# A change to a kernel

A Trainium2 kernel in raw Bass for eight cores. Each change is traced through the code before it is run; then its result is given, and at the end why.

## The inputs

From the reference program:

~~~python
D_MODEL = 2048
BATCH = 4
SEQ = 2048
DEPTH = 1
DEC_BATCH = 128
DEC_SEQ = 8
CHUNK = 128
A_WIDTH = 1024
A_GROUPS = 4
A_GROUP_DIM = A_WIDTH // A_GROUPS
B_WIDTH = 1024
CONV_W = 3
N_MEM = 256
X_HEADS = 4
X_HEAD_DIM = D_MODEL // X_HEADS
D_FF = 4 * D_MODEL
EPS = 1e-6
IN_WIDTHS = (A_WIDTH, A_WIDTH, B_WIDTH, B_WIDTH, B_WIDTH, D_MODEL, D_MODEL)
IN_WIDTH = sum(IN_WIDTHS)
IN_SPLITS = tuple(int(s) for s in np.cumsum(IN_WIDTHS)[:-1])
def setup_inputs(seed: int = 0) -> dict:
    key = jax.random.key(seed)
    ks = jax.random.split(key, 32)
    f32 = jnp.float32
    def nrm(k, shape, scale=1.0):
        return jax.random.normal(k, shape, f32) * scale
    def gain(k, shape):
        return 1.0 + 0.1 * jax.random.normal(k, shape, f32)
    return {
        "x_prompt": nrm(ks[0], (BATCH, SEQ, D_MODEL)),
        "x_sample": nrm(ks[1], (DEC_BATCH, DEC_SEQ, D_MODEL)),
        "state_conv": nrm(ks[2], (DEPTH, DEC_BATCH, CONV_W - 1, B_WIDTH)),
        "cache_mem_k": nrm(ks[3], (DEPTH, DEC_BATCH, N_MEM, X_HEADS, X_HEAD_DIM)),
        "cache_mem_v": nrm(ks[4], (DEPTH, DEC_BATCH, N_MEM, X_HEADS, X_HEAD_DIM)),
        "mem_prompt": nrm(ks[5], (BATCH, N_MEM, D_MODEL)),
        "norm_mix_g": gain(ks[6], (DEPTH, D_MODEL)),
        "w_in": nrm(ks[7], (DEPTH, D_MODEL, IN_WIDTH), D_MODEL ** -0.5),
        "ln_v_g": gain(ks[8], (DEPTH, A_WIDTH)),
        "ln_v_b": nrm(ks[9], (DEPTH, A_WIDTH), 0.02),
        "w_spatial": nrm(ks[10], (DEPTH, A_GROUPS, CHUNK, CHUNK), CHUNK ** -0.5),
        "b_spatial": gain(ks[11], (DEPTH, A_GROUPS, CHUNK)),
        "conv_w": nrm(ks[12], (DEPTH, CONV_W, B_WIDTH), CONV_W ** -0.5),
        "w_branch_a": nrm(ks[13], (DEPTH, A_WIDTH, D_MODEL), A_WIDTH ** -0.5),
        "w_branch_b": nrm(ks[14], (DEPTH, B_WIDTH, D_MODEL), B_WIDTH ** -0.5),
        "w_mix_out": nrm(ks[15], (DEPTH, D_MODEL, D_MODEL), D_MODEL ** -0.5),
        "norm_x_g": gain(ks[16], (DEPTH, D_MODEL)),
        "norm_mem_g": gain(ks[17], (DEPTH, D_MODEL)),
        "w_q": nrm(ks[18], (DEPTH, D_MODEL, D_MODEL), D_MODEL ** -0.5),
        "w_k": nrm(ks[19], (DEPTH, D_MODEL, D_MODEL), D_MODEL ** -0.5),
        "w_v": nrm(ks[20], (DEPTH, D_MODEL, D_MODEL), D_MODEL ** -0.5),
        "w_x_out": nrm(ks[21], (DEPTH, D_MODEL, D_MODEL), D_MODEL ** -0.5),
        "norm_mlp_g": gain(ks[22], (DEPTH, D_MODEL)),
        "w_up": nrm(ks[23], (DEPTH, D_MODEL, D_FF), D_MODEL ** -0.5),
        "w_down": nrm(ks[24], (DEPTH, D_FF, D_MODEL), D_FF ** -0.5),
        "norm_final_g": gain(ks[25], (D_MODEL,)),
    }
~~~

## The kernel

This version passes the check below. Parts that the changes do not touch are left out, as marked.

~~~python
import numpy as np
from contextlib import ExitStack
import concourse.bass as bass
import concourse.mybir as mybir
# ... lines 5 to 10 stand in the diff
NCORES = 8
P = 128
D = 2048
KC = 16
NPR = 1024
NSM = 128
TO = NPR + NSM
TX = TO + 2
NT = 3
NW = TO // NT
AW = 1024
EPS = 1e-6
# ... lines 23 to 34 stand in the diff
    o = [("x", k) for k in range(KC)]
    for s in range(3):
        for ti in range(9):
# ... lines 38 to 45 left out
            if (s, ti) == (2, 7):
                o.append(("mb",))
    for n in CXBU:
        c = int(n[2])
# ... lines 50 to 58 stand in the diff
        if k:
            o.append(("st", 1, k - 1))
# ... lines 61 to 95 left out
    for fg in range(4):
        if fg:
            o += [("up", fg, j) for j in range(KC)]
        for m in range(8):
            for i in PRODS:
# ... lines 101 to 107 stand in the diff
    for s in range(3):
        for ti in range(9):
# ... lines 110 to 119 left out
    for c in range(8):
        o += [(n, c) for n in ("cs", "t0", "t0s", "pl", "pss")]
        if c:
            o += [("Vb", c - 1, 0), ("Vo", c - 1), ("Vb", c - 1, 1)]
# ... lines 124 to 130 stand in the diff
    o += [("stc", 0)] + [("ex", 0, t) for t in range(8)]
    for h in range(1, 4):
# ... lines 133 to 143 left out
    for fg in range(4):
# ... lines 145 to 147 left out
def dve_order():
# ... lines 149 to 156 left out
    for n in CXBU:
        c = int(n[2])
        if n[:2] == "cx":
# ... lines 160 to 164 left out
            else:
# ... lines 166 to 176 stand in the diff
        o += [("mx", 0, p), ("nm", 0, p)]
# ... lines 178 to 198 left out
    for fg in range(4):
        for c in range(8):
            if c == 7:
                o += [("wp", fg, 0), ("w1", fg, 0)]
            o.append(("ur", fg, 2 * c))
# ... lines 204 to 218 stand in the diff
    for n in CXBU:
# ... lines 220 to 222 left out
        else:
            o.append((("bu", c), "w_bu", c, ("U", c)))
# ... lines 225 to 233 stand in the diff
        o += [(("q", h, i), "w_q", 2 * h + i, ("q", h, 2 * i + 1)) for i in range(2)]
        o += [(("xo", h - 1, i), "w_xo", 2 * (h - 1) + i, ("xo", h - 1, 8 * i + 7)) for i in range(2)]
    o += [(("xo", 3, i), "w_xo", 6 + i, ("xs", 1)) for i in range(2)]
    for fg in range(4):
# ... lines 238 to 240 left out
def set_units():
    o = []
    for u in pe_order():
# ... lines 244 to 248 left out
        elif n == "B":
# ... lines 250 to 257 stand in the diff
            o.append((u, "dve", ("r1", u[1])))
# ... lines 259 to 268 left out
        elif n == "up":
# ... lines 270 to 276 stand in the diff
        return nc.dram_tensor(name, list(shape), F32, kind="ExternalOutput").ap()
# ... lines 278 to 293 left out
    mk_o = dout("mk", [P, KC, P])
# ... lines 295 to 298 left out
    PE = {n: i + 1 for i, n in enumerate(pe_order())}
    ACT = {n: i + 1 for i, n in enumerate(act_order())}
    DVE = {n: i + 1 for i, n in enumerate(dve_order())}
# ... lines 302 to 308 stand in the diff
    def slab_before(i):
        return max(j for j in range(i) if slab_slot[j] == slab_slot[i])
# ... lines 311 to 319 left out
    kv_units = [("k", 0, b) for b in range(16)]
# ... lines 321 to 325 left out
    with es:
        def sb(name, shape, dt=F32):
            return es.enter_context(nc.sbuf_tensor(name, list(shape), dt))
        def pst(name, shape, dt=F32):
            return es.enter_context(nc.psum_tensor(name, list(shape), dt))
        BIG = sb("BIG", [P, 16 * TX // 2 + 16 * TO // 2])
        X = BIG[:, 0:8 * TX].bitcast(BF16).rearrange("p (k t) -> p k t", k=KC)
        Y = BIG[:, 8 * TX:8 * TX + 8 * TO].bitcast(BF16).rearrange("p (k t) -> p k t", k=KC)
        R = BIG[:, 0:16 * TO].rearrange("p (k t) -> p k t", k=KC)
        Mr = sb("M", [P, 8 * TO])
        vraw = Mr[:, :].rearrange("p (i n) -> p i n", i=9)
        Mb = Mr[:, :].bitcast(BF16)
        M = Mb.rearrange("p (k t) -> p k t", k=KC)
        H = M
# ... lines 340 to 345 left out
        Zr = sb("Z", [P, 8 * TO])
# ... lines 347 to 349 left out
        lng = Zr[:, 3204:4228]
        lnb = Zr[:, 4228:5252]
        pbuf = Zr[:, 5252:5252 + 1026]
        samp = Zr[:, 6278:6438].rearrange("p (b t) -> p b t", t=10)
# ... lines 354 to 360 stand in the diff
        KT = Ur[:, 0:2048].bitcast(BF16).rearrange("p (k m) -> p k m", k=KC)
        Vb = Ur[:, 2048:4096].bitcast(BF16).rearrange("p (a d) -> p a d", a=2)
        HS = UW[:, 0:12 * TH].bitcast(BF16).rearrange("p (c q t) -> p c q t", c=8, q=3)
        tu = UW[:, 12 * TH:12 * TH + TO]
        sqsm = Ur[:, 2 * TO:2 * TO + 1024].bitcast(BF16).rearrange("p (k t) -> p k t", k=KC)
        wbuf = sb("wbuf", [P, NB, SLAB], BF16)
        S = UW[:, 4096:6404]
# ... lines 368 to 370 left out
        dg = S[:, 1156:1156 + TO].rearrange("p (i t) -> p i t", i=9)
        sqz = Zr[:, 0:2 * TO].bitcast(BF16).rearrange("p (a t) -> p a t", a=4)
        dgz = Zr[:, 2 * TO:3 * TO].rearrange("p (i t) -> p i t", i=9)
        ss = Zr[:, 3 * TO:3 * TO + 9]
# ... lines 375 to 388 stand in the diff
        triu_b = pns[:, 0:P]
        ident_f = sb("ident_f", [P, P])
        ident_b = sb("ident_b", [P, P], BF16)
        ones_f = sb("ones_f", [P, P])
        ones_b = sb("ones_b", [P, 2], BF16)
        gn = sb("gn", [P, 5, KC])
# ... lines 395 to 398 left out
        rt = st[:, 1:11]
# ... lines 400 to 409 left out
        PS = pst("PS", [P, 8, 512])
        acc = [PS[:, 0:3, :], PS[:, 3:6, :]]
        mb = [PS[:, 6, :], PS[:, 7, :]]
        pair = {n: PS[:, b:b + 2, 0:TQ] for n, b in (("b", 4), ("c", 2), ("a", 0), ("d", 6))}
        st3 = PS[:, 7, 300:309]
# ... lines 415 to 418 left out
        pe_unit, act_op, dve_op = sem("pe_unit"), sem("act_op"), sem("dve_op")
# ... lines 420 to 422 left out
        w_in = [sem("w_in%d" % b) for b in range(NB)]
# ... lines 424 to 426 left out
        kst_out = sem("kst_out")
        chunkv_out, conv_out, y_out = sem("chunkv_out"), sem("conv_out"), sem("y_out")
        block = es.enter_context(nc.Block())
        def t3(ap):
            return ap.rearrange("p (a t) -> p a t", a=NT)
        def q2(ap):
            return ap.rearrange("p (a t) -> p a t", a=2)
        def twice(ap):
# ... lines 435 to 440 stand in the diff
            return slice(0, 512) if s == 0 else slice(256 + 256 * s, 512 + 256 * s)
        def acc_of(u):
            return acc[set_at[u] % 2]
# ... lines 444 to 446 left out
        def _(e):
# ... lines 448 to 462 left out
            e.dma_start(out=chunkv_o[:, :], in_=vraw[:, 8, :]).then_inc(chunkv_out, 16)
            for s in range(8):
                e.wait_ge(act_op, ACT["Vo", s])
                e.dma_start(out=mv_o[:, s * 256:(s + 1) * 256], in_=kst).then_inc(kst_out, 16)
            e.wait_ge(act_op, ACT["pss", 7])
            e.dma_start(out=convp_o[:, :, :], in_=pl[:, :, :]).then_inc(conv_out, 16)
# ... lines 469 to 484 stand in the diff
            e.wait_ge(chunkv_out, 16)
            e.wait_ge(kst_out, 16 * 16)
        @block.gpsimd
        def _(e):
            for i in range(4):
                if i >= 2:
                    e.wait_ge(dve_op, DVE["X", 3 * i - 5])
                e.dma_start(out=wbuf[:, i // 2, (i % 2) * 2048:(i % 2) * 2048 + 2048],
                            in_=W["w_vx"][i // 2, :, (i % 2) * 2048:(i % 2) * 2048 + 2048]).then_inc(v_in[i], 16)
            e.wait_ge(dve_op, DVE["X", 8])
            loads = []
            for i, (name, w, row, last) in enumerate(slabs):
# ... lines 497 to 505 stand in the diff
                    e.wait_ge(pe_unit, need)
                if what == "w" and i == NB:
# ... lines 508 to 512 left out
                else:
                    _, h, b = kv_units[i]
                    src = ck if what == "k" else cv
# ... lines 516 to 519 left out
        def _(e):
            def slab(name, nk=KC):
                i = slab_at[name]
                e.wait_ge(w_in[slab_slot[i]], slab_in(i))
                return wbuf[:, slab_slot[i], :].rearrange("p (k n) -> p k n", k=nk)
            def take_set(u):
                n = set_at[u]
                if n >= 2:
                    _, eng, op = sets[n - 2]
                    if eng == "act":
                        e.wait_ge(act_op, ACT[op])
                    else:
                        e.wait_ge(dve_op, DVE[op])
                else:
                    e.wait_ge(act_op, ACT["vs", 2, 8])
                return acc[n % 2]
            def linear(a, wb, col, src, k0=0, ks=range(KC), nk=KC, halo=False):
                for k in ks:
                    for t in range(NT):
                        w = NW + 2 if halo and t == NT - 1 else NW
                        m = e.matmul(a[:, t, 0:w], lhsT=wb[:, k0 + k, col:col + P],
                                     rhs=src[:, k0 + k, t * NW:t * NW + w], start=(k == 0), stop=(k == nk - 1))
                return m
# ... lines 543 to 548 left out
            for u in pe_order():
# ... lines 550 to 588 left out
                elif kind in ("B", "U"):
                    a = take_set(u)
                    wb = slab(("bu", u[1]))
# ... lines 592 to 595 left out
                elif kind == "Z":
# ... lines 597 to 599 left out
                    e.wait_ge(act_op, ACT["Vb", c, 1])
                    for ti in range(8):
# ... lines 602 to 612 stand in the diff
                        e.wait_ge(dve_op, DVE["ya", 7])
                    linear(a, wb, (u[1] % 2) * P, Y, 0 if kind == "BA" else 8, range(8), 8).then_inc(pe_unit, 1)
# ... lines 615 to 625 left out
                elif kind == "mb":
                    e.wait_ge(dve_op, DVE["mdg",])
                    e.wait_ge(act_op, ACT["rbc", 0, 2])
                    e.matmul(mb[0][:, 0:256], lhsT=ones_f[:, :], rhs=mdg.rearrange("p i m -> p (i m)"), start=True,
                             stop=True).then_inc(pe_unit, 1)
                elif kind == "K":
                    n = u[1]
# ... lines 633 to 638 stand in the diff
                        m = e.matmul(mb[n % 2][:, 0:256], lhsT=wb[:, k, (n % 2) * P:(n % 2 + 1) * P], rhs=mnT[:, k, :],
                                     start=(k == 0), stop=(k == KC - 1))
                    m.then_inc(pe_unit, 1)
                elif kind == "V":
                    s, mt = u[1], u[2]
                    wb = slab(("V", s))
# ... lines 645 to 828 left out
                elif kind == "dm":
# ... lines 830 to 840 left out
                    elif i == 5:
# ... lines 842 to 845 left out
                        wt, out, first = ws[:, 0:8, :], pair["c"], True
                        rhs = [M[:, 8 + c, TH:TO] for c in range(8)]
                    elif i == 1:
                        if m:
                            e.wait_ge(dve_op, DVE["d7", fg, m - 1])
                        wt, out, first = ws[:, 16:24, :], pair["a"], True
                        rhs = [HS[:, c, 2, :] for c in range(8)]
                    elif i == 4:
                        e.wait_ge(dve_op, DVE["d2", fg, m])
                        wt, out, first = raw[:, 8:16, :], pair["b"], False
                        rhs = [M[:, 8 + c, 0:TH] for c in range(8)]
                    elif i == 3:
                        e.wait_ge(dve_op, DVE["d5", fg, m])
                        wt, out, first = raw[:, 0:8, :], pair["c"], False
# ... lines 860 to 868 stand in the diff
                            e.wait_ge(act_op, ACT["rbc", 2, 2])
                        wt, out, first = raw[:, 24:32, :], pair["d"], True
                        rhs = [HS[:, c, 0, :] for c in range(8)]
                    for c in range(8):
# ... lines 873 to 878 left out
                        for hf in range(2):
                            mm = e.matmul(out[:, hf, :], lhsT=wt[:, c, :], rhs=rhs[c][:, hf * TQ:(hf + 1) * TQ],
                                          start=(first and c == 0), stop=(c == 7), skip_group_check=True)
                    mm.then_inc(pe_unit, 1)
                elif kind == "st3":
                    m = u[1]
                    e.wait_ge(act_op, ACT["sq", 3, 2 * m + 1])
                    e.wait_ge(dve_op, DVE["ss", m - 1] if m else DVE["d6", 3, 0])
                    if m == 7:
                        e.wait_ge(dve_op, DVE["d6", 3, 7])
                    for k in (2 * m, 2 * m + 1):
                        for t in range(9):
                            mm = e.matmul(st3[:, t:t + 1], lhsT=sqz[:, k % 4, t * P:(t + 1) * P], rhs=ones_b[:, 0:1],
# ... lines 892 to 903 stand in the diff
                kind = u[0]
# ... lines 905 to 1001 left out
                elif kind == "mrs":
                    e.wait_ge(pe_unit, PE["ms", 3])
                    e.activation(out=mrt, in_=mb[1][:, 0:2], func=AF.Sqrt, scale=1.0 / D, bias=epsc).then_inc(act_op, 1)
                elif kind == "mbc":
                    e.wait_ge(pe_unit, PE["mb",])
                    e.copy(out=rbm, in_=mb[0][:, 0:256]).then_inc(act_op, 1)
# ... lines 1008 to 1015 stand in the diff
                    e.activation(out=Vb[:, mt, s * 256:(s + 1) * 256], in_=mb[mt][:, 0:256], func=AF.Copy,
# ... lines 1017 to 1057 left out
        def _(e):
            for u in dve_order():
# ... lines 1060 to 1083 left out
                elif kind == "rc":
# ... lines 1085 to 1087 left out
                    e.reciprocal(out=rt[:, 0:w], in_=rt[:, 0:w]).then_inc(dve_op, 1)
                elif kind == "dg":
# ... lines 1090 to 1096 stand in the diff
                                    op0=ALU.mult).then_inc(dve_op, 1)
                elif kind == "rr":
                    e.wait_ge(act_op, ACT["rbc", 0, 2])
                    e.tensor_tensor(out=rr, in0=rbc[:, :], in1=rbc[:, :], op=ALU.mult).then_inc(dve_op, 1)
# ... lines 1101 to 1248 left out
                    e.tensor_tensor(out=t3(Y[:, c, :]), in0=acc_of(("U", c))[:, :, 0:NW], in1=t3(tz),
                                    op=ALU.mult).then_inc(dve_op, 1)
                elif kind == "mn":
                    q = u[1]
                    e.wait_ge(mem_in, 16)
# ... lines 1254 to 1271 stand in the diff
                    src = ("BA" if h == 0 else "BB", j)
                    e.wait_ge(pe_unit, PE[src])
                    e.wait_ge(act_op, ACT["sg", j, h])
                    e.tensor_tensor(out=t3(G[:, q, :]), in0=acc_of(src)[:, :, 0:NW], in1=t3(G[:, q, :]),
                                    op=ALU.mult).then_inc(dve_op, 1)
                elif kind == "mm":
# ... lines 1278 to 1283 stand in the diff
                elif kind == "mrc":
                    e.wait_ge(act_op, ACT["mrs",])
                    e.reciprocal(out=mrt, in_=mrt).then_inc(dve_op, 1)
                elif kind == "mdg":
                    e.wait_ge(dve_op, DVE["mrc",])
                    e.wait_ge(pe_unit, PE["rb", 0, 2])
                    e.tensor_tensor(out=mdg, in0=ident_f[:, :].unsqueeze(1).to_broadcast([P, 2, P]),
                                    in1=mrt.unsqueeze(2).to_broadcast([P, 2, P]), op=ALU.mult).then_inc(dve_op, 1)
                elif kind == "Kb":
                    n = u[1]
                    e.wait_ge(pe_unit, PE["K", n])
# ... lines 1295 to 1303 stand in the diff
                    src = ("mix", k) if kind == "r1" else u
                    if kind == "r1":
                        e.wait_ge(xr_in[k], 16)
                    e.wait_ge(pe_unit, PE[src])
# ... lines 1308 to 1411 left out
                elif kind in ("h1", "h2", "h3", "h4"):
# ... lines 1413 to 1422 left out
                    elif kind == "h3":
                        e.wait_ge(dve_op, DVE["h2", fg, c])
                        e.tensor_tensor(out=lo[:, TH:TO], in0=lo[:, TH:TO], in1=hi[:, TH:TO],
                                        op=ALU.subtract).then_inc(dve_op, 1)
                    else:
                        e.tensor_tensor(out=hi[:, 0:TH], in0=hi[:, 0:TH], in1=lo[:, 0:TH], op=ALU.subtract).then_inc(
                            dve_op, 1)
                elif kind in ("d1", "d2", "d3", "d4", "d5", "d6", "d7"):
# ... lines 1431 to 1437 stand in the diff
                        e.tensor_tensor(out=diag, in0=diag, in1=twice(pair["b" if i == 2 else "c"]),
                                        op=ALU.subtract).then_inc(dve_op, 1)
                    elif i in (4, 3):
                        o = r[:, :, 0 if i == 4 else 1, :, :]
                        e.tensor_tensor(out=o, in0=twice(pair["b" if i == 4 else "c"]), in1=o, op=ALU.add).then_inc(
# ... lines 1443 to 1446 left out
                elif kind == "ss":
                    m = u[1]
                    e.wait_ge(pe_unit, PE["st3", m])
                    if m == 0:
                        e.tensor_copy(out=ss, in_=st3).then_inc(dve_op, 1)
# ... lines 1452 to 1460 stand in the diff
    return nc
# ... lines 1462 to 1466 left out
def _slabs(w, ncol=256):
    rows, cols = w.shape
    return np.ascontiguousarray(w.reshape(rows // P, P, cols // ncol, ncol).transpose(2, 1, 0, 3)).reshape(
        cols // ncol, P, -1)
def _make_in_maps(x_prompt, x_sample, state_conv, cache_mem_k, cache_mem_v, mem_prompt,
# ... lines 1472 to 1475 left out
    A = lambda a: np.ascontiguousarray(np.asarray(a, dtype=f))
# ... lines 1477 to 1479 left out
        return np.asarray(gv, dtype=f).reshape(KC, P).T
# ... lines 1481 to 1484 left out
    ws = np.asarray(w_spatial[0], dtype=f)
# ... lines 1486 to 1492 left out
    wi = A(w_in[0])
    def cols(off, n=AW):
        return wi[:, off:off + n].reshape(D, n // P, P)
    def pair(a, b):
        return np.concatenate([a, b], axis=2).reshape(D, -1)
    wa, wb = A(w_branch_a[0]), A(w_branch_b[0])
    w_xo = A(w_x_out[0]).reshape(4, 4, P, 2, 1024).transpose(0, 3, 2, 1, 4)
# ... lines 1500 to 1511 stand in the diff
    in_maps = []
    for c in range(NCORES):
        b, half = c // 2, c % 2
        x = np.zeros((TX, D), dtype=f)
# ... lines 1516 to 1543 left out
        b, half = c // 2, c % 2
# ... lines 1545 to 1560 left out
~~~

## The check

Each version is built for the chip and then run in the instruction-level simulator with its race detector on. The run must end, and the outputs must be finite and agree with the reference within bounds. A version can fail by a data race, a semaphore race, a deadlock, NaN or inf, wrong values, a read of memory that it has not written, or a refusal by the build. The simulator fills memory that was never written with NaN and refuses most reads of bytes that still belong to an earlier tile.

## Change 1, to the kernel above

~~~diff
--- before.py
+++ after.py
@@ -5,6 +5,7 @@
 from concourse.bass_utils import run_bass_kernel_spmd
 F32 = mybir.dt.float32
 BF16 = mybir.dt.bfloat16
+I32 = mybir.dt.int32
 AF = mybir.ActivationFunctionType
 ALU = mybir.AluOpType
 AX = mybir.AxisListType
@@ -23,12 +24,13 @@
 OFF_U, OFF_V, OFF_B, OFF_C, OFF_XIN, OFF_GA, OFF_GB = 0, 1024, 2048, 3072, 4096, 5120, 7168
 SCALE = 512 ** -0.5
 NB = 3
-NKV = 7
+NKV = 11
 SLAB = 4096
 BLK = 1024
 TH = TO // 2
 TQ = TH // 2
 PRODS = (2, 5, 1, 4, 3, 7, 6)
+KFIRST = 6
 V_AFTER = {"cx1": 0, "bu0": 1, "bu1": 2, "bu2": 3, "bu3": 4, "bu4": 5, "bu5": 6, "bu6": 7}
 CXBU = ["cx0", "cx1"] + [n for c in range(6) for n in ("bu%d" % c, "cx%d" % (c + 2))] + ["bu6", "bu7"]
 def pe_order():
@@ -50,9 +52,12 @@
         o += [("C", c), ("I", c)] if n[:2] == "cx" else [("B", c), ("Z", c), ("U", c)]
         if n in V_AFTER:
             o += [("V", V_AFTER[n], 0), ("V", V_AFTER[n], 1)]
+    o += [("K", n) for n in range(2 * KFIRST)]
     for jj in range(8):
         j = 2 * jj
-        o += [("GA", j), ("GA", j + 1), ("GB", j), ("GB", j + 1), ("K", j), ("K", j + 1)]
+        o += [("gm", h, jj, i) for h in range(2) for i in PRODS]
+        if jj < 8 - KFIRST:
+            o += [("K", j + 2 * KFIRST), ("K", j + 2 * KFIRST + 1)]
         o += [("BA", j), ("BB", j), ("BA", j + 1), ("BB", j + 1)]
     for k in range(KC):
         o.append(("mix", k))
@@ -101,7 +106,7 @@
                 if i == 6 and fg == 3 and m:
                     o.append(("st3", m - 1))
                 o.append(("dm", fg, m, i))
-    o += [("st3", 7), ("rbf",)]
+    o += [("st3", 7)] + [("rbf", t) for t in range(NT)]
     return o
 def act_order():
     o = [("sq", 0, k) for k in range(KC)] + [("rs", 0)]
@@ -124,7 +129,7 @@
     o += [("Vb", 7, 0), ("Vo", 7), ("Vb", 7, 1)]
     for jj in range(8):
         j = 2 * jj
-        o += [("sg", j, 0), ("sg", j + 1, 0), ("sg", j, 1), ("sg", j + 1, 1)]
+        o += [("ge2", 0, jj), ("sg", j, 0), ("ge2", 1, jj), ("sg", j + 1, 0), ("sg", j, 1), ("sg", j + 1, 1)]
     for k in range(KC):
         o += [("sq", 1, k), ("xn", 1, k)]
     o.append(("rs", 1))
@@ -166,11 +171,29 @@
                 o += a + b
         else:
             o += [(m, c) for m in ("yb", "z01", "z2", "zr", "zs", "zrs", "ya")]
+    todo = [("rp", 0), ("rp", 1), ("rp", 2)] + [("xp2", k) for k in range(KC)]
+    todo += [(n, c) for c in range(8) for n in ("x1", "x5", "x2", "x3", "x4")]
+    todo[-8:-8] = [(n, 0, 0) for n in ("gwp", "gw1", "gw3", "gw4")]
+    step = -(-len(todo) // (2 * KFIRST - 1))
+    for n in range(2 * KFIRST):
+        if n:
+            o += [("Kb", n - 1), ("Ko", n - 1)]
+        o += todo[step * n:step * (n + 1)]
+    o += [("Kb", 2 * KFIRST - 1), ("Ko", 2 * KFIRST - 1)]
     for jj in range(8):
         j = 2 * jj
-        o += [("g", j, 0), ("g", j + 1, 0), ("g", j, 1), ("g", j + 1, 1)]
-        o += [("Kb", j), ("Ko", j), ("Kb", j + 1), ("Ko", j + 1)]
-        o += [("ma", j), ("mc", j), ("mm", j), ("ma", j + 1), ("mc", j + 1), ("mm", j + 1)]
+        o += [(n, 0, jj) for n in ("ge5", "gt1", "gt4", "g21")]
+        o += [("gwp", 1, jj), ("gw1", 1, jj)]
+        o += [(n, 0, jj) for n in ("gt3", "g12", "gt7", "n11")] + [("gw3", 1, jj), ("gw4", 1, jj)]
+        o += [(n, 0, jj) for n in ("gt6", "n22")]
+        o += [(n, 1, jj) for n in ("ge5", "gt1", "gt4", "g21", "gt3", "g12", "gt7", "n11", "gt6", "n22")]
+        if jj < 8 - KFIRST:
+            n = j + 2 * KFIRST
+            o += [("Kb", n), ("Ko", n), ("Kb", n + 1), ("Ko", n + 1)]
+        o += [("ma", j), ("mc", j), ("mm", j), ("ma", j + 1)]
+        if jj < 7:
+            o += [(n, 0, jj + 1) for n in ("gwp", "gw1", "gw3", "gw4")]
+        o += [("mc", j + 1), ("mm", j + 1)]
     o += [("r1", k) for k in range(KC)] + [("rc", 1)]
     o += [("qs",)] + [("q", 0, c) for c in range(4)]
     for p in range(4):
@@ -204,15 +227,18 @@
             if c:
                 o += [(n, fg, c - 1) for n in ("h1", "h2", "h3", "h4")]
             o.append(("ur", fg, 2 * c + 1))
+        o.append(("d2", fg, 0))
         o += [(n, fg, 7) for n in ("h1", "h2", "h3", "h4")]
         for m in range(8):
-            o += [(n, fg, m) for n in ("w3", "w4", "d2", "d5", "d1", "d4", "d3")]
+            o += [(n, fg, m) for n in (("w3", "w4", "d2", "d5") if m else ("d5", "w3", "w4"))]
+            o += [(n, fg, m) for n in ("d1", "d4", "d3")]
             if m < 7:
                 o += [("wp", fg, m + 1), ("w1", fg, m + 1)]
             o += [("d7", fg, m), ("d6", fg, m)]
             if fg == 3 and m:
                 o.append(("ss", m - 1))
-    o += [("ss", 7), ("rc", 3), ("dg", 3)] + [("y", k) for k in range(KC)]
+    o += [("ss", 7), ("rc", 3)] + [("dgt", t) for t in range(NT)] + [("yt", t) for t in range(NT)]
+    o += [("y", k) for k in range(1, KC)]
     return o
 def slab_order():
     o = [(("v", s), "w_vx", s, ("v", max(s - 1, 0), 8)) for s in range(4)]
@@ -225,9 +251,13 @@
         if n in V_AFTER:
             s = V_AFTER[n]
             o.append((("V", s), "w_v", s, ("V", s, 1)))
+    o += [(("K", s), "w_k", s, ("K", 2 * s + 1)) for s in range(KFIRST)]
     for jj in range(8):
-        o += [(("GA", jj), "w_ga", jj, ("GA", 2 * jj + 1)), (("GB", jj), "w_gb", jj, ("GB", 2 * jj + 1)),
-              (("K", jj), "w_k", jj, ("K", 2 * jj + 1)), (("AB", jj), "w_ab", jj, ("BB", 2 * jj + 1))]
+        o += [(("G", h, jj), ("w_ga", "w_gb")[h], jj, ("gm", h, jj, 6)) for h in range(2)]
+        if jj < 8 - KFIRST:
+            s = jj + KFIRST
+            o.append((("K", s), "w_k", s, ("K", 2 * s + 1)))
+        o.append((("AB", jj), "w_ab", jj, ("BB", 2 * jj + 1)))
     o += [(("mix", s), "w_mix", s, ("mix", 2 * s + 1)) for s in range(8)]
     o += [(("q", 0, i), "w_q", i, ("q", 0, 2 * i + 1)) for i in range(2)]
     for h in range(1, 4):
@@ -250,8 +280,6 @@
             o.append((u, "dve", ("yb", u[1])))
         elif n == "U":
             o.append((u, "dve", ("ya", u[1])))
-        elif n in ("GA", "GB"):
-            o.append((u, "dve", ("g", u[1], 0 if n == "GA" else 1)))
         elif n in ("BA", "BB"):
             o.append((u, "dve", ("ma" if n == "BA" else "mc", u[1])))
         elif n == "mix":
@@ -270,7 +298,7 @@
             o.append((u, "dve", ("ur", u[1], u[2])))
     return o
 def build_program():
-    nc = bass.Bass("TRN2", target_bir_lowering=False)
+    nc = bass.Bass("TRN2", target_bir_lowering=False, dynamic_dma_scratch_size=8192)
     def din(name, shape):
         return nc.dram_tensor(name, list(shape), F32, kind="ExternalInput").ap()
     def dout(name, shape):
@@ -302,7 +330,16 @@
     slabs = slab_order()
     slab_at = {s[0]: i for i, s in enumerate(slabs)}
     first_up = slab_at["up", 0, 0]
-    slab_slot = [i % NB if i < first_up else (first_up + (i - first_up) % 2) % NB for i in range(len(slabs))]
+    first_gate, first_mix = slab_at["G", 0, 0], slab_at["mix", 0]
+    slab_slot = []
+    for i in range(len(slabs)):
+        if first_gate <= i < first_mix:
+            slab_slot.append((first_gate + (i - first_gate) % 2) % NB)
+        elif i < first_up:
+            slab_slot.append(i % NB)
+        else:
+            slab_slot.append((first_up + (i - first_up) % 2) % NB)
+    gsum_slot = (first_gate + 2) % NB
     sum_slot = (first_up + 2) % NB
     def slab_in(i):
         return 16 * sum(slab_slot[j] == slab_slot[i] for j in range(2, i + 1))
@@ -354,7 +391,7 @@
         conv = Zr[:, 6438:8742].rearrange("p (a t) -> p a t", a=2)
         junk = Zr[:, 8704:9216]
         xs = [Zr[:, 5252 + 1156 * i:5252 + 1156 * i + TX] for i in range(3)]
-        G = Zr[:, 3204:3204 + 4 * TO].rearrange("p (q t) -> p q t", q=4)
+        G = Zr[:, 3200:3200 + 4 * TO].rearrange("p (q t) -> p q t", q=4)
         UW = sb("UW", [P, 4096 + 2308 + 1536 + 256])
         Ur = UW[:, 0:4096]
         mst = Ur[:, :].rearrange("p (k m) -> p k m", k=KC)
@@ -375,14 +412,22 @@
         msq = S[:, 0:1024].bitcast(BF16).rearrange("p (a k m) -> p a k m", a=2, k=4)
         mdg = S[:, 1156:1412].rearrange("p (i m) -> p i m", i=2)
         kst = Zr[:, 8960:9216]
+        kso = Mr[:, 5792:7840].rearrange("p (k m) -> p k m", k=KC)
+        rp32 = Mr[:, 4640:5792]
+        rpb = Mr[:, 7840:8416].bitcast(BF16)
         rbc = sb("rbc", [P, TX])
         CA = UW[:, 6404:7940]
         bspb = CA[:, 0:512].rearrange("p (g t) -> p g t", g=4)
         WsT = CA[:, 512:1024].bitcast(BF16).rearrange("p (a g t) -> p a g t", a=2, g=4)
         sconvT = CA[:, 1024:1280].rearrange("p (c n) -> p c n", c=8)
         pss = CA[:, 1280:1536].rearrange("p (c b k) -> p c b k", c=8, b=16)
+        KX = sb("KX", [P, 2048])
+        XS = [r[:, TQ * i:TQ * (i + 1)].bitcast(BF16) for r, n in (
+            (Zr[:, 2048:3200], 4), (Zr[:, 7808:8960], 4), (S, 8), (CA, 4), (KX, 4)) for i in range(n)]
+        ge = KX[:, 1152:1152 + TH]
         kvr = [t[:, c:c + 512].bitcast(BF16) for t, c in (
-            (rbc, 0), (rbc, 512), (CA, 0), (CA, 512), (CA, 1024), (S, 1156), (S, 1668))]
+            (KX, 0), (KX, 512), (KX, 1024), (KX, 1536), (rbc, 0), (rbc, 512), (CA, 0), (CA, 512), (CA, 1024), (S, 1156),
+            (S, 1668))]
         sts = UW[:, 7940:8196]
         rbm = sts[:, :]
         pns = sb("pns", [P, 256], BF16)
@@ -435,6 +480,12 @@
             return ap.unsqueeze(1).to_broadcast([P, 2, 2, TQ])
         def h_of(j):
             return j // 2 + 8 * (j % 2)
+        def gbank(h, i):
+            b = {2: 4, 4: 4, 6: 4, 5: 2, 3: 2, 1: 0, 7: 0}[i]
+            b = b if h == 0 or b == 2 else 4 - b
+            return PS[:, b:b + 2, 0:TQ]
+        def ghalf(h, nt, half):
+            return q2(G[:, 2 * nt + h, half * TH:(half + 1) * TH])
         def vb_of(s, ti):
             return vbank[ti] if s == 0 and ti < 7 else vbank[v_number(s, ti) % 6]
         def v_cols(s):
@@ -469,16 +520,15 @@
             e.dma_start(out=convs_o[:, :, :, :], in_=pss).then_inc(conv_out, 16)
             for m in range(8):
                 e.wait_ge(dve_op, DVE["Ko", 2 * m + 1])
-                e.dma_start(out=mk_o[:, 2 * m:2 * m + 2, :],
-                            in_=kst.rearrange("p (a n) -> p a n", a=2)).then_inc(kst_out, 16)
-            e.wait_ge(pe_unit, PE["GB", 15])
+                e.dma_start(out=mk_o[:, 2 * m:2 * m + 2, :], in_=kso[:, 2 * m:2 * m + 2, :]).then_inc(kst_out, 16)
+            e.wait_ge(pe_unit, PE["gm", 1, 7, 6])
             for k in range(8):
                 e.dma_start(out=R[:, k, :], in_=xT[k, :, 0:TO]).then_inc(xr_in[k], 16)
             e.wait_ge(pe_unit, PE["BB", 15])
             for k in range(8, KC):
                 e.dma_start(out=R[:, k, :], in_=xT[k, :, 0:TO]).then_inc(xr_in[k], 16)
             for k in range(KC):
-                e.wait_ge(dve_op, DVE["y", k])
+                e.wait_ge(dve_op, DVE["y", k] if k else DVE["yt", NT - 1])
                 e.dma_start(out=y_o[k, :, :], in_=R[:, k, :]).then_inc(y_out, 16)
             e.wait_ge(y_out, 16 * KC)
             e.wait_ge(conv_out, 32)
@@ -497,9 +547,11 @@
                 if i < 2:
                     continue
                 need = PE[slabs[slab_before(i)][3]] if i >= NB else 0
+                if first_mix <= i < first_mix + NB and slab_slot[i] == gsum_slot:
+                    need = PE["gm", 1, 7, 1]
                 loads.append((need, i, "w", i))
             for i, u in enumerate(kv_units):
-                need = PE[kv_units[i - NKV]] if i >= NKV else PE["mix", 0]
+                need = PE[kv_units[i - NKV]] if i >= NKV else PE["mix", i // 3]
                 loads.append((need, PE[u], u[0], i))
             for need, _, what, i in sorted(loads, key=lambda x: (x[0], x[2] != "w", x[1])):
                 if need:
@@ -602,11 +654,61 @@
                         m = e.matmul(mb[ti // 4][:, (ti % 4) * P:(ti % 4 + 1) * P], lhsT=Y[:, c, ti * P:(ti + 1) * P],
                                      rhs=WsT[:, 0, c // 2, :], start=True, stop=True)
                     m.then_inc(pe_unit, 1)
-                elif kind in ("GA", "GB"):
-                    a = take_set(u)
-                    wb = slab((kind, u[1] // 2))
-                    linear(a, wb, (u[1] % 2) * P, X).then_inc(pe_unit, 1)
+                elif kind == "gm":
+                    h, jj, i = u[1], u[2], u[3]
+                    raw = slab(("G", h, jj), 32)
+                    ws = wbuf[:, gsum_slot, :].rearrange("p (k n) -> p k n", k=32)
+                    out, first = gbank(h, i), i in (2, 5, 1, 6)
+                    prev = (1, jj - 1) if h == 0 else (0, jj)
+                    if i == 2:
+                        e.wait_ge(dve_op, DVE["gw1", h, jj])
+                        wt, rhs = ws[:, 8:16, :], [X[:, c, 0:TH] for c in range(8)]
+                        if h:
+                            e.wait_ge(dve_op, DVE["gt7", 0, jj])
+                        elif jj:
+                            e.wait_ge(dve_op, DVE["ma", 2 * jj - 1])
+                        else:
+                            e.wait_ge(dve_op, DVE["ya", 7])
+                            e.wait_ge(dve_op, DVE["xp2", 7])
+                    elif i == 5:
+                        wt, rhs = ws[:, 0:8, :], [X[:, 8 + c, TH:TO] for c in range(8)]
+                        if h:
+                            e.wait_ge(dve_op, DVE["g12", 0, jj])
+                        elif jj:
+                            e.wait_ge(dve_op, DVE["mc", 2 * jj - 1])
+                        else:
+                            e.wait_ge(dve_op, DVE["xp2", 15])
+                    elif i == 1:
+                        wt, rhs = ws[:, 16:24, :], [XS[3 * c + 2] for c in range(8)]
+                        if h:
+                            e.wait_ge(dve_op, DVE["gt6", 0, jj])
+                        elif jj == 0:
+                            e.wait_ge(dve_op, DVE["x2", 7])
+                    elif i == 4:
+                        wt, rhs = raw[:, 8:16, :], [X[:, 8 + c, 0:TH] for c in range(8)]
+                        e.wait_ge(act_op, ACT["ge2", h, jj])
+                        if h == 0 and jj == 0:
+                            e.wait_ge(dve_op, DVE["x4", 7])
+                    elif i == 3:
+                        wt, rhs = raw[:, 0:8, :], [X[:, c, TH:TO] for c in range(8)]
+                        e.wait_ge(dve_op, DVE["ge5", h, jj])
+                    elif i == 7:
+                        wt, rhs = raw[:, 16:24, :], [XS[3 * c + 1] for c in range(8)]
+                        e.wait_ge(dve_op, DVE["gt1", h, jj])
+                        e.wait_ge(dve_op, DVE["gw3", h, jj])
+                    else:
+                        wt, rhs = raw[:, 24:32, :], [XS[3 * c] for c in range(8)]
+                        e.wait_ge(dve_op, DVE["g21", h, jj])
+                        e.wait_ge(dve_op, DVE["gw4", h, jj])
+                    for c in range(8):
+                        for hf in range(2):
+                            mm = e.matmul(out[:, hf, :], lhsT=wt[:, c, :], rhs=rhs[c][:, hf * TQ:(hf + 1) * TQ],
+                                          start=(first and c == 0), stop=(c == 7), skip_group_check=True)
+                    mm.then_inc(pe_unit, 1)
                 elif kind in ("BA", "BB"):
+                    jj = u[1] // 2
+                    if u[1] % 2 == 0:
+                        e.wait_ge(dve_op, DVE["gt7" if kind == "BA" else "gt6", 1, jj])
                     a = take_set(u)
                     wb = slab(("AB", u[1] // 2))
                     if u == ("BA", 0):
@@ -633,6 +735,7 @@
                     wb = slab(("K", n // 2))
                     if n < 2:
                         e.wait_ge(dve_op, DVE["z2", 7])
+                        e.wait_ge(act_op, ACT["Vb", 7, 1])
                     if n >= 2:
                         e.wait_ge(dve_op, DVE["Ko", n - 2])
                     for k in range(KC):
@@ -860,9 +963,11 @@
                         rhs = [M[:, c, TH:TO] for c in range(8)]
                     elif i == 7:
                         e.wait_ge(dve_op, DVE["d1", fg, m])
+                        e.wait_ge(dve_op, DVE["w3", fg, m])
                         wt, out, first = raw[:, 16:24, :], pair["a"], False
                         rhs = [HS[:, c, 1, :] for c in range(8)]
                     else:
+                        e.wait_ge(dve_op, DVE["w4", fg, m])
                         if m:
                             e.wait_ge(dve_op, DVE["d6", fg, m - 1])
                         else:
@@ -892,12 +997,11 @@
                                           start=(k == 2 * m and t == 0), stop=(k == 2 * m + 1), skip_group_check=True)
                     mm.then_inc(pe_unit, 1)
                 elif kind == "rbf":
-                    a = acc[0]
-                    e.wait_ge(dve_op, DVE["dg", 3])
-                    for t in range(NT):
-                        m = e.matmul(a[:, t, 0:NW], lhsT=ones_f[:, :],
-                                     rhs=dgz[:, 3 * t:3 * t + 3, :].rearrange("p i t -> p (i t)"), start=True, stop=True)
-                    m.then_inc(pe_unit, 1)
+                    t = u[1]
+                    e.wait_ge(dve_op, DVE["dgt", t])
+                    e.matmul(acc[0][:, t, 0:NW], lhsT=ones_f[:, :],
+                             rhs=dgz[:, 3 * t:3 * t + 3, :].rearrange("p i t -> p (i t)"), start=True,
+                             stop=True).then_inc(pe_unit, 1)
         @block.scalar
         def _(e):
             for u in act_order():
@@ -1008,8 +1112,16 @@
                 elif kind == "sg":
                     j, h = u[1], u[2]
                     q = 2 * (j % 2) + h
-                    e.wait_ge(dve_op, DVE["g", j, h])
+                    e.wait_ge(dve_op, DVE["n22" if j % 2 else "n11", h, j // 2])
                     e.activation(out=G[:, q, :], in_=G[:, q, :], func=AF.Sigmoid).then_inc(act_op, 1)
+                elif kind == "ge2":
+                    h, jj = u[1], u[2]
+                    if h:
+                        e.wait_ge(dve_op, DVE["gt4", 0, jj])
+                    elif jj:
+                        e.wait_ge(dve_op, DVE["gt4", 1, jj - 1])
+                    e.wait_ge(pe_unit, PE["gm", h, jj, 2])
+                    e.copy(out=q2(ge), in_=gbank(h, 2)).then_inc(act_op, 1)
                 elif kind == "Vb":
                     s, mt = u[1], u[2]
                     e.wait_ge(pe_unit, PE["V", s, mt])
@@ -1090,7 +1202,7 @@
                     if u[1] == 0:
                         e.wait_ge(ident_in, 16)
                     e.wait_ge(dve_op, DVE["rc", u[1]])
-                    e.tensor_tensor(out=dgz if u[1] == 3 else dg, in0=ident_f[:, :].unsqueeze(1).to_broadcast([P, 9, P]),
+                    e.tensor_tensor(out=dg, in0=ident_f[:, :].unsqueeze(1).to_broadcast([P, 9, P]),
                                     in1=rt[:, 0:9].unsqueeze(2).to_broadcast([P, 9, P]), op=ALU.mult).then_inc(dve_op, 1)
                 elif kind == "dgh":
                     e.tensor_scalar(out=dgh, in0=ident_f[:, P - 2:P], scalar1=rt[:, 9:10], scalar2=None,
@@ -1254,18 +1366,98 @@
                     e.tensor_tensor(out=mnT[:, 4 * q:4 * q + 4, :], in0=mst[:, 4 * q:4 * q + 4, :],
                                     in1=gn[:, 4, 4 * q:4 * q + 4].unsqueeze(2).to_broadcast([P, 4, 256]),
                                     op=ALU.mult).then_inc(dve_op, 1)
-                elif kind == "g":
-                    j, h = u[1], u[2]
-                    q = 2 * (j % 2) + h
-                    src = ("GA" if h == 0 else "GB", j)
-                    e.wait_ge(pe_unit, PE[src])
-                    if j >= 2:
-                        e.wait_ge(dve_op, DVE["mm", j - 2])
-                    elif h == 0:
-                        e.wait_ge(act_op, ACT["pss", 7])
+                elif kind == "rp":
+                    if u[1] == 0:
+                        e.wait_ge(chunkv_out, 16)
                         e.wait_ge(dve_op, DVE["ya", 7])
-                    e.tensor_tensor(out=t3(G[:, q, :]), in0=acc_of(src)[:, :, 0:NW], in1=t3(rbc[:, 0:TO]),
-                                    op=ALU.mult).then_inc(dve_op, 1)
+                        e.tensor_scalar(out=rp32.bitcast(I32), in0=rbc[:, 0:TO].bitcast(I32), scalar1=0x7F800000,
+                                        scalar2=None, op0=ALU.bitwise_and).then_inc(dve_op, 1)
+                    elif u[1] == 1:
+                        e.wait_ge(dve_op, DVE["rp", 0])
+                        e.tensor_copy(out=rpb, in_=rp32).then_inc(dve_op, 1)
+                    else:
+                        e.tensor_scalar(out=rbc[:, 0:TO].bitcast(I32), in0=rbc[:, 0:TO].bitcast(I32), scalar1=0x007FFFFF,
+                                        scalar2=0x3F800000, op0=ALU.bitwise_and, op1=ALU.bitwise_or).then_inc(dve_op, 1)
+                elif kind == "xp2":
+                    k = u[1]
+                    e.wait_ge(dve_op, DVE["rp", 1])
+                    e.wait_ge(pe_unit, PE["U", 7])
+                    e.tensor_tensor(out=X[:, k, 0:TO], in0=X[:, k, 0:TO], in1=rpb, op=ALU.mult).then_inc(dve_op, 1)
+                elif kind in ("x1", "x2", "x3", "x4", "x5"):
+                    c = u[1]
+                    lo, hi = X[:, c, 0:TO], X[:, 8 + c, 0:TO]
+                    if kind == "x1":
+                        e.wait_ge(dve_op, DVE["xp2", 8 + c])
+                        if c == 0:
+                            e.wait_ge(act_op, ACT["pss", 7])
+                        e.tensor_tensor(out=XS[3 * c], in0=lo[:, 0:TH], in1=lo[:, TH:TO], op=ALU.add).then_inc(dve_op, 1)
+                    elif kind == "x5":
+                        e.tensor_tensor(out=XS[3 * c + 1], in0=hi[:, 0:TH], in1=hi[:, TH:TO], op=ALU.add).then_inc(dve_op, 1)
+                    elif kind == "x2":
+                        e.tensor_tensor(out=XS[3 * c + 2], in0=lo[:, 0:TH], in1=hi[:, TH:TO], op=ALU.add).then_inc(dve_op, 1)
+                    elif kind == "x3":
+                        e.wait_ge(dve_op, DVE["x2", c])
+                        e.tensor_tensor(out=lo[:, TH:TO], in0=lo[:, TH:TO], in1=hi[:, TH:TO],
+                                        op=ALU.subtract).then_inc(dve_op, 1)
+                    else:
+                        e.tensor_tensor(out=hi[:, 0:TH], in0=hi[:, 0:TH], in1=lo[:, 0:TH], op=ALU.subtract).then_inc(
+                            dve_op, 1)
+                elif kind in ("gwp", "gw1", "gw3", "gw4"):
+                    h, jj = u[1], u[2]
+                    i = slab_at["G", h, jj]
+                    raw, ws = wbuf[:, slab_slot[i], :], wbuf[:, gsum_slot, :]
+                    if kind == "gwp":
+                        e.wait_ge(w_in[slab_slot[i]], slab_in(i))
+                        if h or jj:
+                            e.wait_ge(pe_unit, PE["gm", 0, jj, 5] if h else PE["gm", 1, jj - 1, 5])
+                        else:
+                            e.wait_ge(pe_unit, PE[slabs[max(n for n in range(i) if slab_slot[n] == gsum_slot)][3]])
+                        e.tensor_tensor(out=ws[:, 0:2 * BLK], in0=raw[:, 0:2 * BLK], in1=raw[:, 2 * BLK:4 * BLK],
+                                        op=ALU.add).then_inc(dve_op, 1)
+                    elif kind == "gw1":
+                        if h or jj:
+                            e.wait_ge(pe_unit, PE["gm", 0, jj, 1] if h else PE["gm", 1, jj - 1, 1])
+                        e.tensor_tensor(out=ws[:, 2 * BLK:3 * BLK], in0=raw[:, 0:BLK], in1=raw[:, BLK:2 * BLK],
+                                        op=ALU.add).then_inc(dve_op, 1)
+                    else:
+                        x, y = (2, 1) if kind == "gw3" else (3, 0)
+                        e.wait_ge(dve_op, DVE["gw1", h, jj])
+                        e.tensor_tensor(out=raw[:, x * BLK:(x + 1) * BLK], in0=raw[:, x * BLK:(x + 1) * BLK],
+                                        in1=raw[:, y * BLK:(y + 1) * BLK], op=ALU.subtract).then_inc(dve_op, 1)
+                elif kind == "ge5":
+                    h, jj = u[1], u[2]
+                    e.wait_ge(act_op, ACT["ge2", h, jj])
+                    e.wait_ge(pe_unit, PE["gm", h, jj, 5])
+                    e.tensor_tensor(out=q2(ge), in0=gbank(h, 5), in1=q2(ge), op=ALU.add).then_inc(dve_op, 1)
+                elif kind == "gt1":
+                    h, jj = u[1], u[2]
+                    e.wait_ge(dve_op, DVE["ge5", h, jj])
+                    e.wait_ge(pe_unit, PE["gm", h, jj, 1])
+                    if jj:
+                        e.wait_ge(dve_op, DVE["mm", 2 * jj - 1])
+                    e.tensor_tensor(out=ghalf(h, 1, 1), in0=gbank(h, 1), in1=q2(ge), op=ALU.subtract).then_inc(dve_op, 1)
+                elif kind == "gt4":
+                    h, jj = u[1], u[2]
+                    e.wait_ge(pe_unit, PE["gm", h, jj, 4])
+                    e.tensor_tensor(out=ghalf(h, 0, 0), in0=gbank(h, 4), in1=q2(ge), op=ALU.subtract).then_inc(dve_op, 1)
+                elif kind in ("g21", "g12"):
+                    h, jj = u[1], u[2]
+                    nt, half = (1, 0) if kind == "g21" else (0, 1)
+                    e.wait_ge(dve_op, DVE["rp", 2])
+                    e.tensor_tensor(out=ghalf(h, nt, half), in0=gbank(h, 4 if nt else 3),
+                                    in1=q2(rbc[:, half * TH:(half + 1) * TH]), op=ALU.mult).then_inc(dve_op, 1)
+                elif kind in ("gt3", "gt7", "gt6"):
+                    h, jj, i = u[1], u[2], int(kind[2])
+                    o = ghalf(h, 0, 0) if i == 7 else ghalf(h, 1, 1)
+                    e.wait_ge(pe_unit, PE["gm", h, jj, i])
+                    e.wait_ge(dve_op, DVE[{3: "gt1", 7: "gt4", 6: "gt3"}[i], h, jj])
+                    e.tensor_tensor(out=o, in0=gbank(h, i), in1=o, op=ALU.add).then_inc(dve_op, 1)
+                elif kind in ("n11", "n22"):
+                    h, jj = u[1], u[2]
+                    half = 0 if kind == "n11" else 1
+                    e.wait_ge(dve_op, DVE["gt6" if half else "gt7", h, jj])
+                    e.tensor_tensor(out=ghalf(h, half, half), in0=ghalf(h, half, half),
+                                    in1=q2(rbc[:, half * TH:(half + 1) * TH]), op=ALU.mult).then_inc(dve_op, 1)
                 elif kind in ("ma", "mc"):
                     j, h = u[1], (0 if kind == "ma" else 1)
                     q = 2 * (j % 2) + h
@@ -1278,6 +1470,8 @@
                     j = u[1]
                     if j == 0:
                         e.wait_ge(chunkv_out, 16)
+                    if j == 10:
+                        e.wait_ge(kst_out, 16 * 16)
                     e.wait_ge(dve_op, DVE["mc", j])
                     e.tensor_tensor(out=M[:, j, :], in0=G[:, 2 * (j % 2), :], in1=G[:, 2 * (j % 2) + 1, :],
                                     op=ALU.add).then_inc(dve_op, 1)
@@ -1295,9 +1489,9 @@
                     e.tensor_tensor(out=KT[:, n, :], in0=mb[n % 2][:, 0:256], in1=rbm, op=ALU.mult).then_inc(dve_op, 1)
                 elif kind == "Ko":
                     n = u[1]
-                    if n % 2 == 0:
-                        e.wait_ge(kst_out, 16 * (8 + n // 2))
-                    e.tensor_tensor(out=kst[:, (n % 2) * P:(n % 2 + 1) * P], in0=mb[n % 2][:, 0:P],
+                    if n == 0:
+                        e.wait_ge(chunkv_out, 16)
+                    e.tensor_tensor(out=kso[:, n, :], in0=mb[n % 2][:, 0:P],
                                     in1=rbm[:, 0:P], op=ALU.mult).then_inc(dve_op, 1)
                 elif kind in ("r1", "xo"):
                     k = u[-1]
@@ -1431,7 +1625,10 @@
                     fg, m, i = u[1], u[2], int(kind[1])
                     r = R[:, 2 * m:2 * m + 2, :].rearrange("p n (h a t) -> p n h a t", h=2, a=2)
                     e.wait_ge(pe_unit, PE["dm", fg, m, i])
-                    e.wait_ge(dve_op, DVE[u] - 1)
+                    before = {2: ("d6", fg, m - 1), 5: ("d2", fg, m), 1: ("d5", fg, m), 4: ("d1", fg, m), 3: ("d4", fg, m),
+                              7: ("d3", fg, m), 6: ("d7", fg, m)}[i]
+                    if m or i != 2:
+                        e.wait_ge(dve_op, DVE[before])
                     if i in (2, 5):
                         diag = R[:, 2 * m:2 * m + 2, :].rearrange("p n (h t) -> p (n h) t", h=2)[:, 0:4:3, :]
                         diag = diag.rearrange("p n (a t) -> p n a t", a=2)
@@ -1452,9 +1649,21 @@
                     else:
                         e.wait_ge(dve_op, DVE["ss", m - 1])
                         e.tensor_tensor(out=ss, in0=st3, in1=ss, op=ALU.add).then_inc(dve_op, 1)
+                elif kind == "dgt":
+                    t = u[1]
+                    e.wait_ge(dve_op, DVE["rc", 3])
+                    e.tensor_tensor(out=dgz[:, 3 * t:3 * t + 3, :],
+                                    in0=ident_f[:, :].unsqueeze(1).to_broadcast([P, 3, P]),
+                                    in1=rt[:, 3 * t:3 * t + 3].unsqueeze(2).to_broadcast([P, 3, P]),
+                                    op=ALU.mult).then_inc(dve_op, 1)
+                elif kind == "yt":
+                    t = u[1]
+                    e.wait_ge(pe_unit, PE["rbf", t])
+                    r = R[:, 0, t * NW:(t + 1) * NW]
+                    e.scalar_tensor_tensor(out=r, in0=r, scalar=gn[:, 3, 0:1], in1=acc[0][:, t, 0:NW], op0=ALU.mult,
+                                           op1=ALU.mult).then_inc(dve_op, 1)
                 elif kind == "y":
                     k = u[1]
-                    e.wait_ge(pe_unit, PE["rbf",])
                     e.scalar_tensor_tensor(out=t3(R[:, k, :]), in0=t3(R[:, k, :]), scalar=gn[:, 3, k:k + 1],
                                            in1=acc[0][:, :, 0:NW], op0=ALU.mult, op1=ALU.mult).then_inc(
                         dve_op, 1)
@@ -1500,12 +1709,16 @@
     w_dn = A(w_down[0]).reshape(4, 2, 8, P, 8, 2, P)
     w_dn = np.stack([w_dn[:, k, :, :, :, n] for n, k in ((0, 0), (1, 1), (0, 1), (1, 0))], axis=0)
     w_dn = np.ascontiguousarray(w_dn.transpose(1, 4, 3, 0, 2, 5)).reshape(32, P, SLAB)
+    def blocks(w):
+        b = w.reshape(2, 8, P, 8, 2, P)
+        b = np.stack([b[k, :, :, :, n] for n, k in ((0, 0), (1, 1), (0, 1), (1, 0))], axis=0)
+        return np.ascontiguousarray(b.transpose(3, 2, 0, 1, 4)).reshape(8, P, SLAB)
     w_u = np.ascontiguousarray(A(w_up[0]).reshape(D, 4, 2, 8, P).transpose(0, 1, 3, 2, 4)).reshape(D, 8192)
     shared = dict(
         w_vx=np.concatenate([_slabs(wi[:, OFF_V:OFF_V + 512], 512).reshape(P, 2, SLAB).transpose(1, 0, 2),
                              _slabs(wi[:, OFF_V + 512:OFF_V + AW])], axis=0), w_cx=_slabs(pair(cols(OFF_C), cols(OFF_XIN))),
-        w_bu=_slabs(pair(cols(OFF_B), cols(OFF_U))), w_ga=_slabs(wi[:, OFF_GA:OFF_GA + D]),
-        w_gb=_slabs(wi[:, OFF_GB:OFF_GB + D]), w_ab=_slabs(np.concatenate([wa, wb], axis=0)),
+        w_bu=_slabs(pair(cols(OFF_B), cols(OFF_U))), w_ga=blocks(wi[:, OFF_GA:OFF_GA + D]),
+        w_gb=blocks(wi[:, OFF_GB:OFF_GB + D]), w_ab=_slabs(np.concatenate([wa, wb], axis=0)),
         w_k=_slabs(A(w_k[0])), w_v=_slabs(A(w_v[0])), w_mix=_slabs(A(w_mix_out[0])), w_q=_slabs(A(w_q[0])),
         w_xo=np.ascontiguousarray(w_xo).reshape(8, P, SLAB), w_up=_slabs(w_u), w_down=w_dn,
         gains=gains, cwt=cwt, lnv=lnv, wsp=wsp, bsp=bsp, ident=ident, triu=triu)
~~~

### Trace

1. Hunks in order.
- Constants: I32, NKV 7→11, KFIRST=6.
- `pe_order`: K 0..11 move ahead of the gates, GA/GB become `gm` products, K 12..15 now stand inside jj 0 and 1, rbf is split by t.
- `act_order`: `ge2` added among the `sg`.
- `dve_order`: a `todo` list interleaved with Kb/Ko, then the gate chain; d2/d5 reordered; `dgt`, `yt` added.
- `slab_order` and `slab_slot`: six K slabs first, gates on two slots, the third slot being `gsum_slot`.
- DMA scratch 8192; new KX, XS, ge, kso, rp32, rpb; G moves by 4 floats.
- Sync and gpsimd waits, then the PE, ACT and DVE bodies, then host packing by `blocks`.

2. Space. BIG 8·1154+8·1152 floats = 73792 B; M and Z 36864 each; UW 32784; wbuf 24576; rbc 4616; KX 8192; the printed small tensors 2116 (pns 512, ident_f 512, ident_b 256, ones_f 512, ones_b 4, gn 320). The sum is 219804. The Trainium skill gives 224 KiB active per partition less a descriptor scratch of 16 KiB. With a scratch of 8192 the room is about 221,000, leaving about 1,200 B for the omitted tensors. Before the change it was 211612 against about 212,800, also about 1,200 B. If the new argument counts bytes per partition, KX is paid for exactly.

3. XS extents. 4+4+8+4+4 = 24 pieces of 288 floats. Zr 2048..3200, G 3200..7808, Zr 7808..8960 and kst 8960..9216 meet without overlap. S uses 2304 of 2308; CA uses 1152, clear of pss at 1280; KX uses 1152 and ge 1152..1728. `x1` at c=0 waits `ACT["pss", 7]`, and xp2 waits `PE["U", 7]`. The place of `pl` is left out.

4. kso against M. kso covers Mr 5792..7840, and M row 10 starts at 5760. Could `mm` overwrite a block still being stored? `if j == 10: e.wait_ge(kst_out, 16 * 16)` covers the eight mv and eight mk stores; Ko 15 sits at jj=1, before mm 10. rpb reaches 8416, into vraw row 8, and rp 0 waits chunkv_out. Closed.

5. PSUM. For h=0 product 2 uses banks 4-5, product 5 banks 2-3, product 1 banks 0-1; h=1 swaps 4 and 0. BA waits gt7 of h=1 (banks 4-5), BB waits gt6 (banks 0-1). That suits BA on acc[1]. The parity depends on omitted set lines; dropping four sets per pair leaves parity as it was. `ma` and `mc` waits before the next pair fit the same assignment.

6. KV buffers. i=0..2 wait mix 0 and use KX; rbc is i=4,5 at mix 1; CA is 6..8 at mix 2; S is 9,10 at mix 3. All XS reads by `gm` precede mix 0 on PE, so these loads follow the last readers of XS.

7. The early K phase on DVE. `todo` starts as 3 rp + 16 xp2 + 8·5 = 59 entries. `todo[-8:-8]` inserts four gate weight operations at index 51, giving gwp 51, gw1 52, gw3 53, gw4 54 of 63. `step = -(-len(todo) // (2 * KFIRST - 1))` is ceil(63/11) = 6.
 - n=0 emits todo[0:6].
 - n=1 emits Kb 0, Ko 0, todo[6:12].
 - n=8 emits Kb 7, Ko 7, todo[48:54], so `("gwp", 0, 0)` lies here.
 - n=9 emits Kb 8, Ko 8, todo[54:60]; n=10 emits Kb 9, Ko 9, todo[60:63]; n=11 emits Kb 10, Ko 10; then Kb 11, Ko 11.
 The gwp therefore precedes Kb 8 and Ko 8 in DVE's stream.

8. What does that gwp wait for? With h=0, jj=0 it executes `e.wait_ge(pe_unit, PE[slabs[max(n for n in range(i) if slab_slot[n] == gsum_slot)][3]])`, with i = first_gate. The slabs before it are K0..K5 at first_gate−6..first_gate−1, slots index mod 3. `gsum_slot = (first_gate + 2) % NB` equals (first_gate − 1) mod 3, the slot of K5. K5's last unit is `("K", 2 * s + 1)` with s=5: K 11. The wait is for PE to finish K 11.

9. Can PE finish K 11 while DVE stands there? The unchanged PE branch says `if n >= 2: e.wait_ge(dve_op, DVE["Ko", n - 2])`. K 8 needs Ko 6 and K 9 needs Ko 7; both precede gwp. K 10 needs Ko 8, which stands after gwp on DVE. DVE runs its stream in order (the Trainium skill calls its queue strict FIFO), and the wait is issued in front of gwp, so Ko 8 cannot pass it. PE stands at K 10 waiting for Ko 8; DVE stands at gwp waiting for K 11. The counts are exact unit numbers: pe_unit can reach at most PE["K", 9], two short of K 11.

10. Could another engine release either counter? pe_unit increments shown come from PE matmuls; dve_op from DVE operations. The slab load is not the obstacle: G 0 0 goes into the slot whose previous user is K3, last unit K 7, already complete. ACT's next gate work, ge2, needs `gm`, later on PE. Sync waits at Ko 9 for its fifth mk store. Nothing breaks the cycle.

11. Later gates, briefly. gwp for jj+1 sits between ma and mc of j+1 and waits `PE["gm", 1, jj, 5]`, earlier on PE than BA, so that pattern has no such cycle. In the last phase d2 of m=0 comes before h1..h4, and the explicit `before` waits match the listed chain. The raw bitwise tensor_scalar operations are on int32 views; the Trainium skill describes exact raw-bit mode. Halving the DMA scratch leaves a small doubt only.

12. Weighing. PSUM parity and the omitted `pl` location are unresolved possibilities. The cycle K 10 → Ko 8 → gwp 0,0 → K 11 → K 10 follows from printed orders and constants and holds on every schedule. The forecast is a stop in the K phase, before any gate product is issued.

Verdict before the run: it deadlocks (chance of passing: 4 in 100).

### Result

The version deadlocked.

~~~text
DeadlockException: Deadlock detected!
simulate(): machine quiescent with 5 timeline(s) still parked — deadlock:
  Core 0: PE waits for DVE, DVE waits for PE.
  Core 0: PE is stuck at I-3615 (EventSemaphore, just before kernel.py:742): dve_op (Sem102) is 271 and must be >= 276. DVE I-19864 (TensorTensor, kernel.py:1415) would add 1, but comes 1 instruction after I-19863, where DVE is stuck; 1044 more instructions would add to it.
  Core 0: DVE is stuck at I-19863 (EventSemaphore, just before kernel.py:1415): pe_unit (Sem100) is 110 and must be >= 112. PE I-3631 (Matmult, kernel.py:742) would add 1, but comes 16 instructions after I-3615, where PE is stuck; 772 more instructions would add to it.
  Core 0: ACT is stuck at I-18813 (EventSemaphore, just before kernel.py:1124): pe_unit (Sem100) is 110 and must be >= 113. PE I-3631 (Matmult, kernel.py:742) would add 1, but comes 16 instructions after I-3615, where PE is stuck; 772 more instructions would add to it.
  Core 0: SP is stuck at I-125 (EventSemaphore, just before kernel.py:523): dve_op (Sem102) is 271 and must be >= 284. DVE I-19864 (TensorTensor, kernel.py:1415) would add 1, but comes 1 instruction after I-19863, where DVE is stuck; 1044 more instructions would add to it.
  Core 0: PL is stuck at I-265 (EventSemaphore, just before kernel.py:564): pe_unit (Sem100) is 110 and must be >= 119. PE I-3631 (Matmult, kernel.py:742) would add 1, but comes 16 instructions after I-3615, where PE is stuck; 772 more instructions would add to it.
~~~

## Trying a fix

Steps 7 to 9 found this fault. PE's missing 276 is Ko 8, behind the stuck gwp (272), gw1, gw3 and Kb 8. DVE's 112 is K 11; 110 is K 9. The gate sums belong behind Ko 9, outside the evenly cut todo list.

~~~diff
--- before.py
+++ after.py
@@ -174,5 +174,4 @@
     todo = [("rp", 0), ("rp", 1), ("rp", 2)] + [("xp2", k) for k in range(KC)]
     todo += [(n, c) for c in range(8) for n in ("x1", "x5", "x2", "x3", "x4")]
-    todo[-8:-8] = [(n, 0, 0) for n in ("gwp", "gw1", "gw3", "gw4")]
     step = -(-len(todo) // (2 * KFIRST - 1))
     for n in range(2 * KFIRST):
@@ -180,4 +179,5 @@
             o += [("Kb", n - 1), ("Ko", n - 1)]
         o += todo[step * n:step * (n + 1)]
+    o += [(n, 0, 0) for n in ("gwp", "gw1", "gw3", "gw4")]
     o += [("Kb", 2 * KFIRST - 1), ("Ko", 2 * KFIRST - 1)]
     for jj in range(8):
~~~

The gate sums now follow Ko 10, so PE can reach K 11 without them; gm 0 0 2 waits for gw1, whose only PE need is K 11. The step stays 6 and the 59 entries fit. Counts come from the order, and no storage changes. What remains is what the deadlock hid: the bank parity of BA and BB, the place of pl, and the gate arithmetic in the later phases. Chance of passing: 83 in 100.

The patched version failed with a data race.

~~~text
PsumBankConflict: PSUM bank conflict (core 0): PE WRITE(PS) and the earlier DVE READ(PS) both use PSUM bank 0, partitions 0-31, and nothing orders them: the earlier instruction is DVE instruction #314 and engine PE is only synchronized with DVE instructions through #312. Two engines may not access one 2048-byte PSUM bank within the same 32-partition quadrant at the same time, reads included and whether or not their bytes overlap (here partitions 0-127 on DVE and 0-127 on PE): the bank is one single-ported RAM per partition and the hardware does not arbitrate. On trn2 the NEFF runs to completion and NRT reports TRAINIUM_NC_ERROR_TYPE_PSUM_COLLISION (NRT_EXEC_COMPLETED_WITH_ERR, code 1004), a colliding read can return corrupted data and a colliding Activation or DVE write is mostly dropped; measured for every pairing of a PE write, an Activation read or write and a DVE read or write in one block, clean across quadrants and across banks. Order the two with a semaphore wait, or put them on different banks. (neuron-cc's scheduler fences such pairs, in a pass concourse does not run; Tile s
~~~

### A second try, on top of the first

The deadlock is gone; a fault it hid now shows. The message, cut after "Tile s", names DVE #314 and PE's knowledge through #312. Counting on from Ko 8 at 276, the patched order gives 312 for gt7 1 0 and 314 for gt6 1 0. Only BA 0 waits for gt7 1 0, and it writes bank 0, so BA takes acc[0], not acc[1] as trace step 5 wanted. The change's gbank puts product 7 of h=1 in banks 4-5 and product 6 in 0-1, which gt6 still reads. The same slip stands at product 2 of the next pair: it writes banks 4-5 after ma, though mc reads acc[1]. A repair must match banks and waits. Swapping the two h cases in gbank mends both places; changing only BA's wait would leave the second.

~~~diff
--- before.py
+++ after.py
@@ -483,5 +483,5 @@
         def gbank(h, i):
             b = {2: 4, 4: 4, 6: 4, 5: 2, 3: 2, 1: 0, 7: 0}[i]
-            b = b if h == 0 or b == 2 else 4 - b
+            b = b if h == 1 or b == 2 else 4 - b
             return PS[:, b:b + 2, 0:TQ]
         def ghalf(h, nt, half):
~~~

gt7 of h=1 now frees banks 0-1 for BA and gt6 frees 4-5 for BB; ma covers the next product 2, mc the next 5 and 1. Between h=0 and h=1 the waits on gt7, g12 and gt6 fit by symmetry. Each pair has four sets, so the parity holds, and all gate readers use gbank. No count or space changes. The risk is a further hidden fault around pl or in the last phases. Chance of passing: 82 in 100.

The patched version passed the check.

The check passes, in the simulator and not on a chip. The patch cures both faults and adds no wait. It moves the first four gate weight operations behind the last `XS` sums and behind `Ko` 10 in DVE's stream. The first hunk alone did not pass, and the second was not run alone. "Only BA 0 waits for gt7 1 0" is true of PE alone: `n11` of h=1, jj=0 waits for it on DVE. The second try rests on left-out lines of `set_units` for the parity on which a pair starts. The message shows it for `BA` 0, and the pass agrees with it for the later pairs.

## Why change 1 failed

The rule comes from the code: two in-order streams stop for good when each waits for something that stands behind the other's wait. Before the change DVE formed no gate weight sums, so no wait of theirs for the last user of a slab slot stood in the middle of the K phase. A chip would hang as well, since the semaphore waits are real.

The second fault has another rule, which the check's message gives: two engines may not use one PSUM bank in the same quadrant without an order between them, whether or not their bytes overlap. So the wait in front of a unit must cover the last reader of every bank in the set that the unit takes. Before the change `GA` and `GB` took their banks through `take_set`, which waits for the operation that read the set last. The `gm` products pick banks by `gbank` and stand outside that list, so `take_set` no longer covers the change between gate products and `BA` or `BB`; the waits written by hand must fit the true parity.

The trace in hindsight. The forecast was right. Steps 7 to 9 decided it, and they hold. The message bears out "two short", and step 10's reading of the Sync wait.

Step 5 finds that the bank table suits `BA` on acc[1], which is true, but the code does not put it there. It is right that four sets fewer per pair leave the parity as it was, but that parity puts `BA` on acc[0]. The `gt7` wait then covers the wrong banks, as does the `ma` wait before the next pair. Step 5 named the left-out set lines as the open point, and step 12 kept it open; the second fault lay there.

The patched version settles step 2's space doubt, because it was built and simulated. It keeps the `XS` places and the halved DMA scratch, so the doubts of step 3 about `pl` and of step 11 about the scratch came to nothing in the check.

To carry over. When work with a wait is inserted into an in-order stream, compute where the wait lands, and check that what it waits for does not itself need, directly or through another engine, a later entry of the same stream. Where banks are picked by hand beside an automatic rotation, work out the rotation's parity before matching waits to banks.
